# A change to a kernel

A Trainium2 kernel in raw Bass. Each change is traced through the code before it is run; then its result is given, and at the end why.

## The inputs

From the reference program:

~~~python
D_MODEL = 1024
BATCH = 1
SEQ = 256
DEPTH = 2
GRID_W = 64
CTX_LEN = 256
N_MIXERS = 2
N_HEADS = 16
HEAD_DIM = D_MODEL // N_HEADS
NA_KH = 8
NA_KW = 16
NA_QCB = NA_KW
NA_KCB = 2 * NA_KW
WA_KV_HEADS = 4
WA_GROUPS = N_HEADS // WA_KV_HEADS
WA_WINDOW = 128
WA_BLOCK = 128
D_FF = 2816
FFN_RES = 0.5
ROPE_BASE = 10000.0
N_MOD = 9
ALPHA = (2 * DEPTH) ** 0.25
BETA = (8 * DEPTH) ** -0.25
LN_EPS = 1e-5
NEG_INF = -1e30
N_NA_LAYERS = (DEPTH + 1) // 2
N_WA_LAYERS = DEPTH // 2
SGU_HEADS = 4
SGU_HEAD_DIM = 64
SGU_W = SGU_HEADS * SGU_HEAD_DIM
CHUNK = 128
FNET_GROUPS = 4
FNET_GROUP_DIM = 64
FNET_W = FNET_GROUPS * FNET_GROUP_DIM
MLA_HEADS = 4
QK_NOPE_DIM = 128
QK_ROPE_DIM = 64
QK_DIM = QK_NOPE_DIM + QK_ROPE_DIM
V_DIM = 128
Q_LORA = 256
KV_LORA = 128
MLA_W = MLA_HEADS * V_DIM
Q_BLOCK = 128
ROPE_THETA = 10000.0
OFF_U = 0
OFF_V = OFF_U + SGU_W
OFF_F = OFF_V + SGU_W
OFF_Q = OFF_F + FNET_W
OFF_KV = OFF_Q + Q_LORA
OFF_KR = OFF_KV + KV_LORA
N_EXPERTS = 16
EPS = 1e-6
def setup_inputs(seed=0):
    out = dict(first_inputs(seed))
    for name, value in second_inputs(seed + 1).items():
        if name != "x":
            out[name + "_2"] = value
    return out
def setup_inputs(seed=0):
    import zlib
    import numpy as np
    out = dict(_drawn_inputs(seed))
    spreads = {}
    factors = {'ctx': 3.528,
     'b_mod': 7.356,
     'na_rpb': 8.0,
     'wa_sinks': 8.0,
     'ctx_2': 3.392,
     'b_ada_2': 4.233,
     'sgu_norm_2': 8.0,
     'b_sgu_2': 8.0,
     'q_lora_norm_2': 8.0,
     'kv_lora_norm_2': 8.0,
     'q_norm_2': 8.0,
     'k_norm_2': 8.0}
    for name, (base, spread) in spreads.items():
        noise = np.random.default_rng([zlib.crc32(name.encode()), seed]).standard_normal(out[name].shape)
        drawn = base * np.exp(spread * noise) if base else spread * noise
        out[name] = __import__('jax').numpy.asarray(drawn.astype(out[name].dtype))
    for name, factor in factors.items():
        out[name] = (out[name] * factor).astype(out[name].dtype)
    return out
~~~

## The kernel

This version passes the check below. Parts that the changes do not touch are left out, as marked.

~~~python
from contextlib import ExitStack, contextmanager
import numpy as np
import concourse.bass as bass
from concourse import mybir
F32 = mybir.dt.float32
F32R = mybir.dt.float32r
ALU = mybir.AluOpType
ACT = mybir.ActivationFunctionType
AXX = mybir.AxisListType.X
ds = bass.ds
P = 128
D = 1024
KD = D // P
S = 256
C = 256
T = S + C
# ... lines 17 to 19 left out
FF = 2816
FT = FF // P
HALVES = ((0, 12), (12, 10))
# ... lines 23 to 32 left out
RING = 4
AHEAD = 3
UNIT = 1024
# ... lines 36 to 43 left out
    at, out = 0, {}
# ... lines 45 to 55 left out
        at, w = lay[name]
# ... lines 57 to 113 left out
    def value(self, key, more=0):
        return self.n.get(key, 0) + self.var.get(key, 0) + more
    def next(self, key, k=1):
        self.n[key] = self.n.get(key, 0) + k
        return self.sem(key), self.value(key)
    def peek(self, key, more=0):
        return self.sem(key), self.value(key, more)
    def filled(self, b):
        return self.sems[f"bank_ready{b}"], self.value(f"bank_read{b}")
    def mark(self, key, k=1):
        self.last = self.next(key, k)
        return self.last[0], k
    @contextmanager
    def loop(self, eng, reps, strides):
        self.settle(eng)
        before = dict(self.n)
        with eng.Fori(0, reps) as i:
            self.var = {key: i * k for key, k in strides.items()}
            yield i
            self.settle(eng)
        self.var = {}
        for key, n in self.n.items():
            grown = n - before.get(key, 0)
            assert grown == strides.get(key, 0), (key, grown)
            self.n[key] = before.get(key, 0) + grown * reps
# ... lines 139 to 142 left out
SEMS = (
# ... lines 144 to 147 left out
    + ["act", "dve", "pe_passed", "act_passed",
# ... lines 149 to 152 left out
       "small_loaded", "ctx_loaded", "moe_in_ready", "norm_ready", "q_ready", "ya_ready", "logits_moved", "softmax_in", "softmax_exp",
# ... lines 154 to 159 stand in the diff
    base = (nc.sbuf_base + 31) // 32 * 32
    top = [base]
    def at(name, shape, dt, offset):
        return nc.alloc_sbuf_tensor_at(name, shape, dt, offset=offset)
    def new(name, shape, dt=F32):
        t = at(name, shape, dt, top[0])
        top[0] += 4 * int(np.prod(shape[1:]))
        assert top[0] <= nc.sbuf_usable_end, (name, top[0], nc.sbuf_usable_end)
        return t
    raw = new("raw", [P, RING, UNIT])
    whi = new("whi", [P, RING, UNIT], F32R)
    wlo = new("wlo", [P, RING, UNIT], F32R)
    h = new("h", [P, KD, T])
    xin_at = top[0]
    xhi = new("xhi", [P, KD, T], F32R)
    xlo = new("xlo", [P, KD, T], F32R)
    big = top[0]
# ... lines 177 to 187 stand in the diff
    sinks, nsinks = small[:, 8:24], small[:, 24:40]
    KB = 1024
    vrow = at("vrow", [P, 4, P], F32, big)
    xtok = at("xtok", [P, 4, D], F32, big + 2 * KB)
# ... lines 192 to 197 stand in the diff
    kS = at("kS", [P, T], F32, big + 36 * KB)
    vF = at("vF", [P, T], F32, big + 38 * KB)
    vS = at("vS", [P, 4, P], F32, big + 40 * KB)
# ... lines 201 to 236 left out
    def tab(name, *cols):
        at0, w = lay[name]
        return tables[:, at0:at0 + w] if not cols else tables[:, at0 + cols[0]:at0 + cols[1]]
# ... lines 240 to 247 stand in the diff
        bank = [ctx.enter_context(nc.psum_tensor(f"bank{b}", [P, T], F32)) for b in range(8)]
        block = ctx.enter_context(nc.Block())
        BANKS = {f"bank_read{b}": 1 for b in range(8)}
        def heads_pair_plan(wa):
            items, pvs, outs = [], {}, {}
            group = 0
            for qq in range(2 if wa else 1):
                for e in range(2):
                    rows = slice(e * HD, (e + 1) * HD)
                    for g in range(1 if wa else 2):
                        for tt in range(2):
                            t = 2 * g + tt
                            items.append(dict(
                                nk=4 if g == 0 else 2, key0=0 if g == 0 else S,
                                ops=[(qS[rows, qq, t * P:(t + 1) * P], kS[rows, 0 if g == 0 else S:T])],
                                bias=(None if g else (tab("ident"), tab("wa_mask", tt * S, (tt + 1) * S)) if wa
# ... lines 264 to 269 left out
                        pvs.setdefault(m + 1, []).append(dict(
                            nk=items[-1]["nk"], pg=group % 2, v0=v0, vc=vc, out=(rows, cols),
                            new=(e == 0 and g == 0), done=(e == 1 and g == (0 if wa else 1))))
# ... lines 273 to 307 left out
        def _(sp):
            n = Counts(s)
            unit_no = [0]
            def unit(src, width):
                slot = unit_no[0] % RING
                unit_no[0] += 1
                sp.wait_ge(*n.next("split_ready"))
# ... lines 315 to 339 stand in the diff
                    for j in range(4):
                        unit(view[:, :, ds(i * 512 + j * P, P)], 1024)
            sp.wait_ge(*n.next("zeroed"))
# ... lines 343 to 359 left out
            for name in ("ln_g", "ln_b"):
                tile, row, cnt = VEC[name]
                sp.dma_start(vrow[row:row + cnt, tile, :], a[name].rearrange("l j (r c) -> (l j r) c", c=P)).then_inc(s["inputs_loaded"], 16)
            sp.dma_start(sinks, a["wa_sinks"][0].unsqueeze(0).broadcast_to([P, HEADS])).then_inc(s["inputs_loaded"], 16)
            sp.dma_start(tables[:, :], a["tables"]).then_inc(s["inputs_loaded"], 16)
            for g, name in enumerate(("x", "ctx")):
# ... lines 366 to 373 stand in the diff
                        for j in range(4):
                            for part in range(3):
                                unit(w[:, :, ds(i * 512 + (j * P + part * D), P)], 1024)
                    columns(a["na_w_o"][0], KD)
                else:
                    w = a["wa_w_qkv"][0].rearrange("(k p) n -> p k n", p=P)
                    kv = a["wa_kv"].rearrange("(k p) n -> p k n", p=P)
                    with n.loop(sp, 4, dict(split_ready=4)) as i:
                        for part in range(2):
                            unit(kv[:, :, ds(i * 256 + part * P, P)], 1024)
# ... lines 384 to 392 stand in the diff
                unit(a["w_kr"][l].rearrange("(k p) n -> p k n", p=P), 1024)
# ... lines 394 to 400 left out
                def down(e):
# ... lines 402 to 412 left out
        def _(pe):
            n = Counts(s, {"split_ready:use": RING})
            use_no = [0]
            pe.sem_inc(s["units_done"], RING)
            for b in range(8):
                pe.sem_inc(s[f"bank_read{b}"], 1)
            def acquire(b):
                pe.wait_ge(*n.next(f"bank_read{b}:free"))
            def evacuated(b):
                pe.wait_ge(*n.peek(f"bank_read{b}:free", 1))
            def passed():
                pe.sem_inc(s["pe_passed"], 1)
            def unit():
                slot = use_no[0] % RING
                use_no[0] += 1
                pe.wait_ge(*n.next("split_ready:use"))
                return slot
            def mods(nblocks):
                loop = {"split_ready:use": 4, "bank_read0:free": 1, "bank_read4:free": 1}
                with n.loop(pe, nblocks, loop):
                    acquire(0)
                    for q in range(4):
                        slot = unit()
                        for kk in range(2):
                            for part, w in enumerate((whi, wlo)):
                                mm = pe.matmul(bank[0][:, :], cond[:, 2 * q + kk, :], w[:, slot, kk * 512:(kk + 1) * 512],
                                               start=(q + kk + part == 0), stop=(q == 3 and kk == 1 and part == 1))
                        mm.then_inc(s["units_done"], 1)
                    acquire(4)
                    evacuated(0)
                    passed()
                    for j in range(4):
                        mm = pe.transpose(bank[4][:, 4 * j:4 * j + 4], mrow[0:4, j * P:(j + 1) * P], tab("ident")[0:4, 0:4])
                    mm.then_inc(s["bank_ready4"], 1)
            def product(b, slot, kt, k0, hi, lo, cols, first, last, x_wait=False):
                for k in range(kt):
                    if x_wait:
                        pe.wait_ge(*n.next("x_ready"))
                    wh, wl = (w[:, slot, k * P:(k + 1) * P] for w in (whi, wlo))
                    o = bank[b][:, cols]
                    pe.matmul(o, wh, hi[:, k0 + k, cols], start=(first and k == 0), stop=False)
# ... lines 454 to 474 stand in the diff
                for k in range(KD):
                    mm = pe.matmul(bank[4][:, cols], tab("mean_d"), h[:, k, cols], start=(k == 0), stop=(k == KD - 1))
# ... lines 477 to 519 left out
            def out_projection(cols):
                evacuated(7)
                with n.loop(pe, 2, {"split_ready:use": 4, **{f"bank_read{b}:free": 1 for b in range(4)}}):
                    for b in range(4):
                        acquire(b)
                        product(b, unit(), KD, 0, aohi, aolo, cols, True, True)
# ... lines 526 to 530 left out
            for k in range(KD):
                b = 5 + k % 2
                acquire(b)
                for t in range(4):
                    mm = pe.transpose(bank[b][:, t * P:(t + 1) * P], xtok[:, t, k * P:(k + 1) * P], tab("ident"))
                mm.then_inc(s[f"bank_ready{b}"], 1)
            pe.wait_ge(*n.next("cond_ready"))
# ... lines 538 to 545 stand in the diff
                if l == 0:
                    loop = {"split_ready:use": 12, "bank_read0:free": 4, "bank_read1:free": 4, "bank_read2:free": 4,
# ... lines 548 to 562 left out
                else:
                    loop = {"split_ready:use": 4, "bank_read0:free": 1, "bank_read1:free": 1, "bank_read2:free": 1,
                            "bank_read3:free": 1, "bank_read4:free": 4 + 2, "bank_read5:free": 4 + 1, "bank_read6:free": 8 + 1,
                            "bank_read7:free": 2, "p_ready": 8, "q_ready": 3}
                    with n.loop(pe, 4, loop):
# ... lines 568 to 577 left out
                        for j, (b, x) in enumerate(((0, kS[:, LAT]), (2, qS[:, 0, LAT]), (3, qS[:, 1, LAT]))):
# ... lines 579 to 581 left out
                            pe.matmul(bank[rb][:, LAT], tab("rot"), x, start=True, stop=True).then_inc(s[f"bank_ready{rb}"], 1)
                        pe.wait_ge(*n.next("q_ready", 3))
                        pe.wait_ge(*n.peek("bank_read6:free", 1))
# ... lines 585 to 591 stand in the diff
                    acquire(b)
                for j, (lhs, rhs) in enumerate(pairs):
# ... lines 594 to 603 left out
            for k in range(KD):
                b = 4 + k % 2
                acquire(b)
# ... lines 607 to 618 stand in the diff
                for j in range(10):
                    acquire(j % 4)
# ... lines 621 to 799 left out
        def _(act):
# ... lines 801 to 803 left out
            def own():
                if n.last is not None:
                    act.wait_ge(*n.last)
            def passed():
                act.sem_inc(s["act_passed"], 1)
            def split():
# ... lines 810 to 812 left out
                slot = split_no[0] % RING
# ... lines 814 to 817 left out
            def units(k):
                for _ in range(k):
                    split()
                act.wait_ge(*n.next("units_done", k))
            SPLIT4 = {**{f"raw_full{r}": 16 for r in range(RING)}, "units_done:free": 4, "units_done": 4, "hi_ready": 4}
            def strides(times=1, **more):
                return {**{k: x * times for k, x in SPLIT4.items()}, **more}
            def condition(name):
                tile, row, cnt = VEC[name]
                src = vec[:, tile, row:row + 2 * KD].rearrange("p (g k) -> p k g", g=2)
                own()
                act.activation(cs[:, :, :], src, ACT.Silu).then_inc(*n.mark("cs_ready"))
            def mods(nblocks):
                with n.loop(act, nblocks, strides(bank_read0=1, bank_read4=1)):
                    units(4)
                    act.activation(mrow[0:4, :], bank[0][0:4, :], ACT.Copy).then_inc(*n.mark("bank_read0"))
                    n.next("bank_read4")
            def split_input():
# ... lines 836 to 852 stand in the diff
                    act.wait_ge(*n.next("centered"))
                    act.activation(hm[:, k, cols], h[:, k, cols], ACT.Square).then_inc(*n.mark("squared"))
                act.wait_ge(*n.filled(5))
                act.activation(tmp[:, 0, cols], bank[5][:, cols], ACT.Sqrt, bias=eps_ln).then_inc(*n.mark("bank_read5"))
            def attend(plan, out_tile, where=BLOCK1, out_bank=7):
                items, pvs, outs, out_cols = plan
                prob, pT, values, out_hi, out_lo = where
                def exp(m):
# ... lines 861 to 867 left out
                    if it["sink"]:
                        own()
                        passed()
                        act.activation(small[:, 4 + m % 2:5 + m % 2], sinks[:, ds(it["qhead"] + out_tile(0) * 2, 1)], ACT.Exp,
                                       bias=small[:, m % 2:m % 2 + 1]).then_inc(*n.mark("sink_exp"))
# ... lines 873 to 888 left out
            def out_projection():
                with n.loop(act, 2, strides(**{f"bank_read{b}": 1 for b in range(4)})):
                    for b in range(4):
                        units(1)
                        n.next(f"bank_read{b}")
# ... lines 894 to 898 left out
            for _ in range(AHEAD):
                split()
# ... lines 901 to 909 stand in the diff
                    more = {"bank_read0": 4, "bank_read1": 4, "bank_read2": 4, "bank_read4": 16,
                            "bank_read5": 16, "bank_read6": 36, "bank_read7": 4,
# ... lines 912 to 922 left out
                else:
                    more = {"bank_read0": 1, "bank_read1": 1, "bank_read2": 1, "bank_read3": 1, "bank_read4": 6,
                            "bank_read5": 5, "bank_read6": 9, "bank_read7": 2,
                            "max_ready": 8, "ao_hi": 2, "sink_exp": 8}
                    with n.loop(act, 4, strides(1, **more)) as i:
# ... lines 928 to 937 left out
                        n.next("bank_read6")
                        attend(WA, lambda qq: i * 2 + qq)
# ... lines 940 to 946 stand in the diff
                for k in range(KD):
                    act.activation(hm[:, k, cols], h[:, k, cols], ACT.Square).then_inc(*n.mark("squared"))
                act.wait_ge(*n.filled(5))
                act.activation(tmp[:, 0, cols], bank[5][:, cols], ACT.Sqrt, bias=eps_rms).then_inc(*n.mark("bank_read5"))
            def square(j, x, c):
                act.activation(sq[:, j, c], x, ACT.Square).then_inc(*n.mark("squared"))
            def root(b, j, c):
                act.wait_ge(*n.filled(b))
                act.activation(tmp[:, j, c], bank[b][:, c], ACT.Sqrt, bias=eps_rms).then_inc(*n.mark(f"bank_read{b}"))
            def copy(b, dst, src):
# ... lines 957 to 970 stand in the diff
                    units(1)
# ... lines 972 to 1092 left out
        def _(dve):
# ... lines 1094 to 1096 left out
            dve.sem_inc(s["split_ready"], RING)
            def own():
                if n.last is not None:
                    dve.wait_ge(*n.last)
            def split():
# ... lines 1102 to 1104 left out
                slot = split_no[0] % RING
# ... lines 1106 to 1109 left out
            def units(k):
                for _ in range(k):
                    split()
                dve.wait_ge(*n.next("units_done", k))
            def strides(times=1, **more):
                return {"hi_ready": 4 * times, "split_ready": 4 * times, "units_done": 4 * times, **more}
            def condition():
                dve.wait_ge(*n.next("cs_ready"))
                dve.tensor_copy(cond[:, :, 0:2], cs[:, :, :]).then_inc(*n.mark("dve"))
# ... lines 1119 to 1152 stand in the diff
            def scale_residual(cols):
# ... lines 1154 to 1187 stand in the diff
                n.next("bank_read5")
                dve.wait_ge(*n.filled(4))
                own()
                dve.tensor_copy(tmp[:, 1, cols], bank[4][:, cols]).then_inc(*n.mark("bank_read4"))
# ... lines 1192 to 1244 left out
            def rotate(b, x):
                dve.wait_ge(*n.filled(b))
                own()
                dve.tensor_tensor(tmp[:, 1, LAT], bank[b][:, LAT], tab("sin"), ALU.mult).then_inc(*n.mark(f"bank_read{b}"))
                own()
# ... lines 1250 to 1262 stand in the diff
            dve.memset(eps_ln, LN_EPS).then_inc(*n.mark("dve"))
            dve.memset(eps_rms, RMS_EPS).then_inc(*n.mark("dve"))
            dve.wait_ge(*n.filled(4))
            own()
            dve.tensor_copy(vec[:, :, :], bank[4][:, :].rearrange("p (j c) -> p j c", c=P)).then_inc(*n.mark("bank_read4"))
# ... lines 1268 to 1276 left out
            for _ in range(AHEAD):
                split()
# ... lines 1279 to 1289 stand in the diff
                            "max_ready": 32, "p_ready": 32, "dve": 32, "ao_hi": 4}
                    with n.loop(dve, 2, strides(3, **more)) as i:
# ... lines 1292 to 1295 left out
                            dve.tensor_copy(kS[:, :], bank[1][:, :]).then_inc(*n.mark("bank_read1"))
# ... lines 1297 to 1299 left out
                            dve.tensor_copy(vS[:, :, :], bank[6][:, :].rearrange("p (t c) -> p t c", c=P)).then_inc(*n.mark("bank_read6"))
                            attend(NA, lambda qq: i * 4 + f)
                else:
                    more = {"bank_read0": 1, "bank_read1": 1, "bank_read2": 1, "bank_read3": 1, "bank_read4": 6,
# ... lines 1304 to 1306 left out
                    with n.loop(dve, 4, strides(1, **more)) as i:
# ... lines 1308 to 1310 left out
                        dve.wait_ge(*n.filled(6))
                        own()
                        dve.tensor_copy(vS[:, :, 0:HD], bank[6][:, :].rearrange("p (t c) -> p t c", c=P)[:, :, 0:HD])\
                            .then_inc(*n.mark("bank_read6"))
                        for j, (b, x) in enumerate(((0, kS[:, LAT]), (2, qS[:, 0, LAT]), (3, qS[:, 1, LAT]))):
# ... lines 1316 to 1327 stand in the diff
                dve.wait_ge(*n.next("bank_read5"))
                own()
                dve.reciprocal(tmp[:, 1, cols], tmp[:, 0, cols]).then_inc(*n.mark("dve"))
                for k in range(KD + 1):
# ... lines 1332 to 1341 stand in the diff
            def copy(b, dst, src, key=None):
                dve.wait_ge(*n.filled(b))
# ... lines 1344 to 1352 left out
            for name in ("qn", "qr"):
                own()
                dve.tensor_scalar(v(name), v(name), QK_DIM ** -0.5, None, ALU.mult).then_inc(*n.mark("dve"))
            own()
            dve.sem_inc(*n.mark("h_ready"))
# ... lines 1358 to 1371 stand in the diff
                for j in range(3):
# ... lines 1373 to 1427 left out
                more = 1 if ctx_too else 0
# ... lines 1429 to 1436 stand in the diff
                    n.next(f"bank_read{b}", nt)
# ... lines 1438 to 1502 left out
                    dve.tensor_tensor(tmp[0:64, 1, :], bank[0][0:64, :], tmp[0:64, 0, :], ALU.add).then_inc(*n.mark("bank_read0"))
# ... lines 1504 to 1510 left out
                    dve.tensor_tensor(tmp[0:64, 2, :], bank[1][0:64, :], tmp[0:64, 2, :], ALU.add).then_inc(*n.mark("bank_read1"))
# ... lines 1512 to 1539 left out
                down()
# ... lines 1541 to 1547 stand in the diff
                for half in range(2):
                    b = 4 + half
                    dve.wait_ge(*n.filled(b))
                    own()
                    dve.tensor_copy(outT[:, t, half * 512:(half + 1) * 512], bank[b][:, :]).then_inc(*n.mark(f"bank_read{b}"))
# ... lines 1553 to 1555 left out
        def _(pool):
            n = Counts(s, BANKS)
# ... lines 1558 to 1563 stand in the diff
                    pool.wait_ge(*n.peek("bank_read7"))
# ... lines 1565 to 1623 left out
~~~

## The check

Each version is built for the chip and then run in the instruction-level simulator with its race detector on. The run must end, and the outputs must be finite and agree with the reference within bounds. A version can fail by a data race, a semaphore race, a deadlock, NaN or inf, wrong values, a read of memory that it has not written, or a refusal by the build. The simulator fills memory that was never written with NaN and refuses most reads of bytes that still belong to an earlier tile. The race detector takes semaphore waits and drains, with what follows from them, as order. Queue order serves between TensorE's matmuls and transposes, except in the row-tile case below; on another engine it does not order a compute instruction's write after an earlier compute instruction's read, whatever the distance. It also counts as data races, when nothing orders them, two engines on one PSUM bank and 32-partition quadrant, reads included; two matmuls from different row tiles of one tiling mode into one bank and quadrant; and two Pool instructions in which different Q7 cores both read or both write the same 16 partitions, the cores being counted from each operand's start partition. A wait on an engine's compute instruction covers its earlier compute instructions. Most reads of SBUF or PSUM bytes last written under another tensor's name are refused, padding included.

## Change 1, to the kernel above

~~~diff
--- before.py
+++ after.py
@@ -154,6 +154,18 @@
        "slots_ready", "slots_used", "est_hi", "est_ready", "gate_low", "gate_in", "gate_ready", "up_low", "hid_ready", "hidT_hi",
        "y_low", "y_stored", "y_free", "y_loaded"]
 )
+FIRST_BLOCKS = 6
+RIDERS = (12, 18, 12, 12)
+def ffn_loops(blocks):
+    done = 0
+    for half, (_, nf) in enumerate(HALVES):
+        for kind, reps in (("up", nf // 2), ("down", KD // 2)):
+            take = min(blocks - done, reps)
+            if take:
+                yield kind, half, 0, take, done
+                done += take
+            if reps > take:
+                yield kind, half, take, reps - take, None
 N_LOADS = DEPTH + 4 + 2 + 1 + 2 + 1 + 6 + 4
 def build(nc, a, out):
     lay, _ = table_layout()
@@ -177,11 +189,10 @@
     top[0] += 64 * 1024
     tables = new("tables", [P, table_layout()[1]])
     vec = new("vec", [P, 4, P])
-    mod = new("mod", [P, 72, 2])
+    mod = new("mod", [P, 3, 72, 2])
     cs = new("cs", [P, KD, 2])
     cond = new("cond", [P, KD, P], F32R)
     tmp = new("tmp", [P, 4, T])
-    mrow = tmp[:, 0, :]
     mt = new("mt", [P, 16])
     small = new("small", [P, 64])
     eps_ln, eps_rms = small[:, 61:62], small[:, 62:63]
@@ -192,6 +203,7 @@
     hhi = at("hhi", [P, 12, T], F32R, big)
     hlo = at("hlo", [P, 12, T], F32R, big + 24 * KB)
     hm = at("hm", [P, KD, T], F32, big + 48 * KB)
+    mrow = at("mrow", [P, 512], F32, big + 48 * KB)
     aohi = at("aohi", [P, KD, T], F32R, big)
     aolo = at("aolo", [P, KD, T], F32R, big + 16 * KB)
     qS = at("qS", [P, 2, T], F32, big + 32 * KB)
@@ -240,8 +252,9 @@
     def v(name, i=0, n=None):
         tile, row, cnt = VEC[name]
         return vec[:, tile, row + i:row + i + (cnt - i if n is None else n)]
-    def mcol(j, k, g):
-        return mod[:, j * KD + k, g:g + 1]
+    MOD_IN = (0, 1, 0, 2)
+    def mcol(m, j, k, g):
+        return mod[:, MOD_IN[m], j * KD + k, g:g + 1]
     SHIFT1, SCALE1, GATE1, SHIFT2, SCALE2, GATE2, SHIFT3, SCALE3, GATE3 = range(9)
     with ExitStack() as ctx:
         s = {name: ctx.enter_context(nc.semaphore(name)) for name in SEMS}
@@ -315,25 +328,30 @@
                 kt, cols = src.shape[1], src.shape[2]
                 dst = raw[:, slot, 0:kt * cols].rearrange("p (k c) -> p k c", k=kt)
                 sp.dma_start(dst, src).then_inc(s[f"raw_full{slot}"], 16)
+            def blocks_of(w):
+                return w.rearrange("(q k p) n -> q p k n", k=2, p=P)
             def mods(w, nblocks):
-                view = w.rearrange("(q k p) n -> q p k n", k=2, p=P)
+                view = blocks_of(w)
                 with n.loop(sp, nblocks, dict(split_ready=4)) as i:
                     for q in range(4):
                         unit(view[q][:, :, ds(i * 512, 512)], 1024)
-            def up_down(w_in, w_out):
+            def up_down(w_in, w_out, blocks, w, first):
                 wi = w_in.rearrange("(k p) n -> p k n", p=P)
                 wo = w_out.rearrange("(k p) n -> p k n", p=P)
-                for f0, nf in HALVES:
-                    with n.loop(sp, nf // 2, dict(split_ready=4)) as i:
-                        for f in range(2):
-                            for part in range(2):
-                                unit(wi[:, :, ds(i * 256 + ((f0 + f) * P + part * FF), P)], 1024)
-                    k = nf // 2
-                    with n.loop(sp, KD // 2, dict(split_ready=4)) as i:
-                        for d in range(2):
-                            for part in range(2):
-                                k0 = f0 + part * k
-                                unit(wo[:, k0:k0 + k, ds(i * 256 + d * P, P)], k * P)
+                view = blocks_of(w)
+                for kind, half, start, reps, m in ffn_loops(blocks):
+                    f0, nf = HALVES[half]
+                    with n.loop(sp, reps, dict(split_ready=4 if m is None else 8)) as i:
+                        for q in range(4):
+                            if m is not None:
+                                unit(view[q][:, :, ds(i * 512 + (first + m) * 512, 512)], 1024)
+                            if kind == "up":
+                                f, part = q // 2, q % 2
+                                unit(wi[:, :, ds(i * 256 + ((f0 + 2 * start + f) * P + part * FF), P)], 1024)
+                            else:
+                                d, part = q // 2, q % 2
+                                k0 = f0 + part * (nf // 2)
+                                unit(wo[:, k0:k0 + nf // 2, ds(i * 256 + (2 * start + d) * P, P)], nf // 2 * P)
             def columns(w, tiles):
                 view = w.rearrange("(k p) n -> p k n", p=P)
                 with n.loop(sp, tiles // 4, dict(split_ready=4)) as i:
@@ -366,8 +384,11 @@
                 sp.dma_start(xtok[:, 2 * g:2 * g + 2, :],
                              a[name][0].rearrange("(t p) d -> p t d", p=P)).then_inc(s["inputs_loaded"], 16)
             for l in range(DEPTH):
-                mods(a["w_mod"][l], 18)
-                up_down(a["ffn_w_in"][l, 0], a["ffn_w_out"][l, 0])
+                if l == 0:
+                    mods(a["w_mod"][0], FIRST_BLOCKS)
+                    up_down(a["ffn_w_in"][0, 0], a["ffn_w_out"][0, 0], RIDERS[0], a["w_mod"][0], FIRST_BLOCKS)
+                else:
+                    up_down(a["ffn_w_in"][1, 0], a["ffn_w_out"][1, 0], RIDERS[2], a["w_ada_2"][0], 0)
                 if l == 0:
                     w = a["na_w_qkv"][0].rearrange("(k p) n -> p k n", p=P)
                     with n.loop(sp, 2, dict(split_ready=12)) as i:
@@ -384,9 +405,8 @@
                         for q in range(2):
                             unit(w[:, :, ds(i * 256 + q * P, P)], 1024)
                     columns(a["wa_w_o"][0], KD)
-                up_down(a["ffn_w_in"][l, 1], a["ffn_w_out"][l, 1])
+                up_down(a["ffn_w_in"][l, 1], a["ffn_w_out"][l, 1], RIDERS[2 * l + 1], a["w_ada_2"][1] if l else a["w_mod"][1], 0)
             for l in range(DEPTH):
-                mods(a["w_ada_2"][l], 12)
                 w = a["w_in_2"][l].rearrange("(k p) n -> p k n", p=P)
                 for j in range(9):
                     unit(w[:, :, j * P:(j + 1) * P], 1024)
@@ -454,21 +474,48 @@
                     pe.matmul(o, wh, lo[:, k0 + k, cols], start=False, stop=False)
                     mm = pe.matmul(o, wl, hi[:, k0 + k, cols], start=False, stop=(last and k == kt - 1))
                 mm.then_inc(s["units_done"], 1)
-            def up_down(cols):
+            def mod_unit(q):
+                if q == 0:
+                    acquire(6)
+                slot = unit()
+                for kk in range(2):
+                    for part, w in enumerate((whi, wlo)):
+                        mm = pe.matmul(bank[6][:, :], cond[:, 2 * q + kk, :], w[:, slot, kk * 512:(kk + 1) * 512],
+                                       start=(q + kk + part == 0), stop=(q == 3 and kk == 1 and part == 1))
+                mm.then_inc(s["units_done"], 1)
+            def mod_turn():
+                acquire(7)
+                evacuated(6)
+                passed()
+                for j in range(4):
+                    mm = pe.transpose(bank[7][:, 4 * j:4 * j + 4], mrow[0:4, j * P:(j + 1) * P], tab("ident")[0:4, 0:4])
+                    if j == 0:
+                        mm.then_inc(s["bank_ready6"], 1)
+                mm.then_inc(s["bank_ready7"], 1)
+            def up_down(cols, blocks):
                 for k in range(KD):
                     pe.wait_ge(*n.next("x_ready"))
-                for half, (f0, nf) in enumerate(HALVES):
-                    loop = {"split_ready:use": 4, **{f"bank_read{b}:free": 1 for b in range(4)}}
-                    with n.loop(pe, nf // 2, loop):
-                        for b in range(4):
-                            acquire(b)
-                            product(b, unit(), KD, 0, xhi, xlo, cols, True, True)
-                    pe.wait_ge(*n.next("hidden_ready", nf))
-                    with n.loop(pe, KD // 2, {"split_ready:use": 4, "bank_read0:free": 1, "bank_read1:free": 1}):
-                        for b in range(2):
-                            acquire(b)
-                            for part in range(2):
+                for kind, half, start, reps, m in ffn_loops(blocks):
+                    nf = HALVES[half][1]
+                    m = m is not None
+                    if kind == "down" and start == 0:
+                        pe.wait_ge(*n.next("hidden_ready", nf))
+                    used = [0, 1, 2, 3] if kind == "up" else [0, 1]
+                    loop = {"split_ready:use": 8 if m else 4, **{f"bank_read{b}:free": 1 for b in used + [6, 7] * m}}
+                    with n.loop(pe, reps, loop):
+                        for q in range(4):
+                            if m:
+                                mod_unit(q)
+                            if kind == "up":
+                                acquire(q)
+                                product(q, unit(), KD, 0, xhi, xlo, cols, True, True)
+                            else:
+                                b, part = q // 2, q % 2
+                                if part == 0:
+                                    acquire(b)
                                 product(b, unit(), nf // 2, part * (nf // 2), hhi, hlo, cols, part == 0, part == 1)
+                        if m:
+                            mod_turn()
             def layer_norm(cols):
                 pe.wait_ge(*n.next("h_ready"))
                 acquire(4)
@@ -538,8 +585,11 @@
             for l in range(DEPTH):
                 ctx_too = l < DEPTH - 1
                 cols = slice(0, T) if ctx_too else LAT
-                mods(18)
-                up_down(slice(0, T))
+                if l == 0:
+                    mods(FIRST_BLOCKS)
+                else:
+                    pe.wait_ge(*n.next("cond_ready"))
+                up_down(slice(0, T), RIDERS[2 * l])
                 layer_norm(slice(0, T))
                 for k in range(KD):
                     pe.wait_ge(*n.next("x_ready"))
@@ -585,7 +635,7 @@
                         attend(WA)
                 out_projection(cols)
                 layer_norm(cols)
-                up_down(cols)
+                up_down(cols, RIDERS[2 * l + 1])
                 layer_norm(cols)
             def small_product(b, pairs, o=slice(0, T), rows=slice(0, P), acq=True, ready=True):
                 if acq:
@@ -607,12 +657,10 @@
                 for t in range(2):
                     mm = pe.transpose(bank[b][:, t * P:(t + 1) * P], xtok[:, t, k * P:(k + 1) * P], tab("ident"))
                 mm.then_inc(s[f"bank_ready{b}"], 1)
-            pe.wait_ge(*n.next("cond_ready"))
             for l in range(DEPTH):
                 ctx_too = l < DEPTH - 1
                 cols = slice(0, T) if ctx_too else LAT
                 tts = range(4 if ctx_too else 2)
-                mods(12)
                 rms_stat(slice(0, T))
                 for k in range(KD):
                     pe.wait_ge(*n.next("x_ready"))
@@ -836,17 +884,26 @@
                 for k in range(KD):
                     act.wait_ge(*n.next("hm_ready"))
                     act.activation(xhi[:, k, :], hm[:, k, :], ACT.Copy).then_inc(*n.mark("xhi_ready"))
-            def up_down(cols):
-                for f0, nf in HALVES:
-                    with n.loop(act, nf // 2, strides(**{f"bank_read{b}": 1 for b in range(4)})):
+            def mod_row():
+                act.activation(mrow[0:4, :], bank[6][0:4, :], ACT.Copy).then_inc(*n.mark("bank_read6"))
+                n.next("bank_read7")
+            def up_down(cols, blocks):
+                for kind, half, start, reps, m in ffn_loops(blocks):
+                    m = m is not None
+                    used = [0, 1, 2, 3] if kind == "up" else [0, 1]
+                    with n.loop(act, reps, strides(1 + m, **{f"bank_read{b}": 1 for b in used + [6, 7] * m})):
                         for f in range(2):
-                            units(2)
-                            act.activation(tmp[:, f, cols], bank[2 * f][:, cols], ACT.Silu).then_inc(*n.mark(f"bank_read{2 * f}"))
-                            n.next(f"bank_read{2 * f + 1}")
-                    with n.loop(act, KD // 2, strides(bank_read0=1, bank_read1=1)):
-                        for b in range(2):
-                            units(2)
-                            n.next(f"bank_read{b}")
+                            if m and f:
+                                units(3)
+                                mod_row()
+                                units(1)
+                            else:
+                                units(4 if m else 2)
+                            if kind == "up":
+                                act.activation(tmp[:, f, cols], bank[2 * f][:, cols], ACT.Silu).then_inc(*n.mark(f"bank_read{2 * f}"))
+                                n.next(f"bank_read{2 * f + 1}")
+                            else:
+                                n.next(f"bank_read{f}")
             def layer_norm(cols):
                 n.next("bank_read4")
                 for k in range(KD):
@@ -901,9 +958,12 @@
             for l in range(DEPTH):
                 ctx_too = l < DEPTH - 1
                 cols = slice(0, T) if ctx_too else LAT
-                mods(18)
+                if l == 0:
+                    mods(FIRST_BLOCKS)
+                else:
+                    condition("c_2")
                 split_input()
-                up_down(slice(0, T))
+                up_down(slice(0, T), RIDERS[2 * l])
                 layer_norm(slice(0, T))
                 split_input()
                 if l == 0:
@@ -940,7 +1000,7 @@
                 out_projection()
                 layer_norm(cols)
                 split_input()
-                up_down(cols)
+                up_down(cols, RIDERS[2 * l + 1])
                 layer_norm(cols)
             def rms_stat(cols):
                 act.wait_ge(*n.next("h_ready"))
@@ -957,14 +1017,12 @@
                 act.wait_ge(*n.filled(b))
                 act.activation(dst, src, ACT.Copy).then_inc(*n.mark(f"bank_read{b}"))
             n.next("h_ready", 7)
-            condition("c_2")
             for b in (4, 5):
                 n.next(f"bank_read{b}", 4)
             for l in range(DEPTH):
                 ctx_too = l < DEPTH - 1
                 cols = slice(0, T) if ctx_too else LAT
                 tts = range(4 if ctx_too else 2)
-                mods(12)
                 rms_stat(slice(0, T))
                 split_input()
                 for j in range(10):
@@ -1119,34 +1177,37 @@
                 own()
                 dve.tensor_tensor(cond[:, :, 2:4], cs[:, :, :], cond[:, :, 0:2].bitcast(F32), ALU.subtract)\
                     .then_inc(*n.mark("cond_ready"))
-            def mods(nblocks, bias, plus_one, halved):
+            def mod_columns(b, m, j):
+                dve.wait_ge(*n.filled(b))
+                own()
+                dve.tensor_copy(mt[:, :], bank[b][:, 0:16]).then_inc(*n.mark(f"bank_read{b}"))
+                own()
+                four = mt[:, :].rearrange("p (j r) -> p j r", r=4)
+                dve.tensor_tensor(mod[:, MOD_IN[m], ds(j * 4, 4), :], four[:, :, 0:2], four[:, :, 2:4], ALU.add).then_inc(*n.mark("dve"))
+            def mods(nblocks):
                 with n.loop(dve, nblocks, strides(bank_read0=1, bank_read4=1, dve=1)) as i:
                     units(4)
                     n.next("bank_read0")
-                    dve.wait_ge(*n.filled(4))
-                    dve.tensor_copy(mt[:, :], bank[4][:, 0:16]).then_inc(*n.mark("bank_read4"))
-                    own()
-                    four = mt[:, :].rearrange("p (j r) -> p j r", r=4)
-                    dve.tensor_tensor(mod[:, ds(i * 4, 4), :], four[:, :, 0:2], four[:, :, 2:4], ALU.add).then_inc(*n.mark("dve"))
-                w = 4 * nblocks
-                dve.tensor_tensor(mod[:, 0:w, :], mod[:, 0:w, :], bias.unsqueeze(2).broadcast_to([P, w, 2]), ALU.add).then_inc(*n.mark("dve"))
-                for j in plus_one:
-                    own()
-                    x = mod[:, j * KD:(j + 1) * KD, :]
-                    dve.tensor_scalar(x, x, 1.0, None, ALU.add).then_inc(*n.mark("dve"))
-                for j in halved:
-                    own()
-                    x = mod[:, j * KD:(j + 1) * KD, :]
-                    dve.tensor_scalar(x, x, 0.5, None, ALU.mult).then_inc(*n.mark("dve"))
+                    mod_columns(4, 0, i)
+            def finish_mods(m, first, blocks, bias, plus_one=(), halved=()):
+                x = mod[:, MOD_IN[m], 4 * first:4 * (first + blocks), :]
+                b = bias[:, 4 * first:4 * (first + blocks)]
+                own()
+                dve.tensor_tensor(x, x, b.unsqueeze(2).broadcast_to([P, 4 * blocks, 2]), ALU.add).then_inc(*n.mark("dve"))
+                for js, op, by in ((plus_one, ALU.add, 1.0), (halved, ALU.mult, 0.5)):
+                    for j in js:
+                        own()
+                        x = mod[:, MOD_IN[m], j * KD:(j + 1) * KD, :]
+                        dve.tensor_scalar(x, x, by, None, op).then_inc(*n.mark("dve"))
             def low(k):
                 dve.wait_ge(*n.next("xhi_ready"))
                 dve.tensor_tensor(xlo[:, k, :], hm[:, k, :], xhi[:, k, :].bitcast(F32), ALU.subtract).then_inc(*n.mark("x_ready"))
-            def modulate(shift, scale):
+            def modulate(m, shift, scale):
                 for k in range(KD + 1):
                     if k < KD:
                         for g, cols in enumerate(GROUPS):
                             own()
-                            dve.tensor_scalar(hm[:, k, cols], h[:, k, cols], mcol(scale, k, g), mcol(shift, k, g),
+                            dve.tensor_scalar(hm[:, k, cols], h[:, k, cols], mcol(m, scale, k, g), mcol(m, shift, k, g),
                                               ALU.mult, ALU.add).then_inc(*n.mark("hm_ready" if g else "dve"))
                     if k:
                         low(k - 1)
@@ -1154,34 +1215,41 @@
                 for k in range(KD):
                     own()
                     dve.tensor_scalar(h[:, k, cols], h[:, k, cols], ALPHA, None, ALU.mult).then_inc(*n.mark("dve"))
-            def residual(b, gate, k, cols):
+            def residual(b, m, gate, k, cols):
                 groups = GROUPS if cols.stop == T else (LAT,)
                 for g, gc in enumerate(groups):
                     own()
                     x = h[:, ds(k, 1), gc]
                     last = g == len(groups) - 1
-                    dve.scalar_tensor_tensor(x, bank[b][:, gc].unsqueeze(1), mod[:, ds(gate * KD + k, 1), g], x, ALU.mult, ALU.add)\
+                    dve.scalar_tensor_tensor(x, bank[b][:, gc].unsqueeze(1), mod[:, MOD_IN[m], ds(gate * KD + k, 1), g], x, ALU.mult, ALU.add)\
                         .then_inc(*n.mark(f"bank_read{b}" if last else "dve"))
-            def up_down(cols, gate):
+            def up_down(cols, m, gate, blocks, to, first):
                 scale_residual(cols)
                 more = 1 if cols.stop == T else 0
-                for f0, nf in HALVES:
-                    with n.loop(dve, nf // 2, strides(dve=2, hidden_ready=2, **{f"bank_read{b}": 1 for b in range(4)})) as i:
+                for kind, half, start, reps, block in ffn_loops(blocks):
+                    rides = block is not None
+                    used = [0, 1, 2, 3] if kind == "up" else [0, 1]
+                    own_steps = 2 if kind == "up" else 2 * more
+                    with n.loop(dve, reps, strides(1 + rides, dve=own_steps + rides, hidden_ready=2 if kind == "up" else 0,
+                                                   **{f"bank_read{b}": 1 for b in used + [6, 7] * rides})) as i:
                         for f in range(2):
-                            units(2)
+                            units(4 if rides else 2)
+                            if rides and f:
+                                n.next("bank_read6")
+                            if kind == "down":
+                                residual(f, m, gate, i * 2 + (2 * start + f), cols)
+                                continue
                             dve.wait_ge(*n.next(f"bank_read{2 * f}"))
                             dve.tensor_tensor(tmp[:, 2 + f, cols], tmp[:, f, cols], bank[2 * f + 1][:, cols], ALU.mult)\
                                 .then_inc(*n.mark(f"bank_read{2 * f + 1}"))
                             own()
                             x = tmp[:, 2 + f, cols].unsqueeze(1)
-                            dve.tensor_copy(hhi[:, ds(i * 2 + f, 1), cols], x).then_inc(*n.mark("dve"))
+                            hi, lo = (y[:, ds(i * 2 + (2 * start + f), 1), cols] for y in (hhi, hlo))
+                            dve.tensor_copy(hi, x).then_inc(*n.mark("dve"))
                             own()
-                            dve.tensor_tensor(hlo[:, ds(i * 2 + f, 1), cols], x, hhi[:, ds(i * 2 + f, 1), cols].bitcast(F32),
-                                              ALU.subtract).then_inc(*n.mark("hidden_ready"))
-                    with n.loop(dve, KD // 2, strides(dve=2 * more, bank_read0=1, bank_read1=1)) as i:
-                        for b in range(2):
-                            units(2)
-                            residual(b, gate, i * 2 + b, cols)
+                            dve.tensor_tensor(lo, x, hi.bitcast(F32), ALU.subtract).then_inc(*n.mark("hidden_ready"))
+                        if rides:
+                            mod_columns(7, to, i + (first + block))
                 own()
                 dve.sem_inc(*n.mark("h_ready"))
             def layer_norm(cols, l, j):
@@ -1250,13 +1318,13 @@
                 dve.tensor_tensor(x, x, tab("cos"), ALU.mult).then_inc(*n.mark("dve"))
                 own()
                 dve.tensor_tensor(x, x, tmp[:, 1, LAT], ALU.add).then_inc(*n.mark("q_ready"))
-            def out_projection(cols):
+            def out_projection(cols, m):
                 scale_residual(cols)
                 more = 1 if cols.stop == T else 0
                 with n.loop(dve, 2, strides(dve=4 * more, **{f"bank_read{b}": 1 for b in range(4)})) as i:
                     for b in range(4):
                         units(1)
-                        residual(b, GATE2, i * 4 + b, cols)
+                        residual(b, m, GATE2, i * 4 + b, cols)
                 own()
                 dve.sem_inc(*n.mark("h_ready"))
             dve.memset(cond[:, :, :].bitcast(F32), 0.0).then_inc(*n.mark("dve"))
@@ -1279,11 +1347,19 @@
             for l in range(DEPTH):
                 ctx_too = l < DEPTH - 1
                 cols = slice(0, T) if ctx_too else LAT
-                mods(18, v(f"b_mod{l}"), (SCALE1, SCALE2, SCALE3), (GATE1, GATE3))
-                modulate(SHIFT1, SCALE1)
-                up_down(slice(0, T), GATE1)
+                if l == 0:
+                    mods(FIRST_BLOCKS)
+                    finish_mods(0, 0, FIRST_BLOCKS, v("b_mod0"), (SCALE1,), (GATE1,))
+                    modulate(0, SHIFT1, SCALE1)
+                    up_down(slice(0, T), 0, GATE1, RIDERS[0], 0, FIRST_BLOCKS)
+                    finish_mods(0, FIRST_BLOCKS, RIDERS[0], v("b_mod0"), (SCALE2, SCALE3), (GATE3,))
+                else:
+                    condition()
+                    modulate(1, SHIFT1, SCALE1)
+                    up_down(slice(0, T), 1, GATE1, RIDERS[2], 2, 0)
+                    finish_mods(2, 0, RIDERS[2], v("b_ada", 0, 48), (1, 4))
                 layer_norm(slice(0, T), l, 0)
-                modulate(SHIFT2, SCALE2)
+                modulate(l, SHIFT2, SCALE2)
                 if l == 0:
                     more = {"bank_read0": 4, "bank_read1": 4, "bank_read2": 4, "bank_read4": 16,
                             "bank_read5": 16, "bank_read6": 36, "bank_read7": 4,
@@ -1316,12 +1392,16 @@
                             rb = 4 + j % 2
                             rotate(rb, x)
                         attend(WA, lambda qq: i * 2 + qq)
-                out_projection(cols)
+                out_projection(cols, l)
                 layer_norm(cols, l, 1)
-                modulate(SHIFT3, SCALE3)
-                up_down(cols, GATE3)
+                modulate(l, SHIFT3, SCALE3)
+                up_down(cols, l, GATE3, RIDERS[2 * l + 1], 2 * l + 1, 0)
+                if l == 0:
+                    finish_mods(1, 0, RIDERS[1], v("b_mod1"), (SCALE1, SCALE2, SCALE3), (GATE1, GATE3))
+                else:
+                    finish_mods(3, 0, RIDERS[3], v("b_ada", 48, 48), (1, 4))
                 layer_norm(cols, l, 2)
-            def rms_modulate(shift, scale, cols, split_too):
+            def rms_modulate(m, shift, scale, cols, split_too):
                 own()
                 dve.sem_inc(*n.mark("h_ready"))
                 groups = [(g, c) for g, c in enumerate(GROUPS) if c.start < cols.stop]
@@ -1332,10 +1412,10 @@
                     if k < KD:
                         for g, c in groups:
                             own()
-                            dve.scalar_tensor_tensor(hm[:, k, c], h[:, k, c], mcol(scale, k, g), tmp[:, 1, c], ALU.mult, ALU.mult)\
+                            dve.scalar_tensor_tensor(hm[:, k, c], h[:, k, c], mcol(m, scale, k, g), tmp[:, 1, c], ALU.mult, ALU.mult)\
                                 .then_inc(*n.mark("dve"))
                             own()
-                            dve.tensor_scalar(hm[:, k, c], hm[:, k, c], mcol(shift, k, g), None, ALU.add)\
+                            dve.tensor_scalar(hm[:, k, c], hm[:, k, c], mcol(m, shift, k, g), None, ALU.add)\
                                 .then_inc(*n.mark("dve" if (g, c) != groups[-1] else "hm_ready" if split_too else "moe_in_ready"))
                     if k and split_too:
                         low(k - 1)
@@ -1358,14 +1438,12 @@
             for k in range(KD):
                 b = 4 + k % 2
                 copy(b, h[:, k, CTX], bank[b][:, 0:S])
-            condition()
             for l in range(DEPTH):
                 ctx_too = l < DEPTH - 1
                 cols = slice(0, T) if ctx_too else LAT
                 tts = range(4 if ctx_too else 2)
                 nt = len(tts)
-                mods(12, v("b_ada", l * 48, 48), (1, 4), ())
-                rms_modulate(0, 1, slice(0, T), True)
+                rms_modulate(2 + l, 0, 1, slice(0, T), True)
                 for j in range(10):
                     units(1)
                     n.next(f"bank_read{j % 4}")
@@ -1429,8 +1507,8 @@
                 with n.loop(dve, 2, strides(dve=4 * more, **{f"bank_read{b}": 1 for b in range(4)})) as i:
                     for b in range(4):
                         units(1)
-                        residual(b, 2, i * 4 + b, cols)
-                rms_modulate(3, 4, cols, False)
+                        residual(b, 2 + l, 2, i * 4 + b, cols)
+                rms_modulate(2 + l, 3, 4, cols, False)
                 copy(4, tmp[0:N_EXP, 0, cols], bank[4][0:N_EXP, cols])
                 copy(5, aff[:, 0:nt, :], bank[5][:, 0:nt * N_EXP].rearrange("p (t e) -> p t e", e=N_EXP))
                 for b in (6, 7):
@@ -1541,7 +1619,7 @@
                 for k in range(KD):
                     b = 4 + k % 4
                     dve.wait_ge(*n.filled(b))
-                    residual(b, 5, k, cols)
+                    residual(b, 2 + l, 5, k, cols)
                 own()
                 dve.sem_inc(*n.mark("h_ready"))
             for t in range(2):
@@ -1558,6 +1636,7 @@
             pool.memset(vrow[:, :, :], 0.0).then_inc(s["zeroed"], 1)
             pool.wait_ge(*n.next("inputs_loaded", N_LOADS * 16))
             pool.wait_ge(*n.next("x_ready", 2 * KD))
+            n.next("bank_read7", RIDERS[0])
             rpb = a["rpb"]
             with n.loop(pool, 2, dict(bank_read7=4, bias_loaded=8 * 64, bias_ready=8)) as i:
                 for f in range(4):
~~~

### Trace

1. The diff, hunk by hunk.
- Constants: `FIRST_BLOCKS = 6`, `RIDERS = (12, 18, 12, 12)`, and `ffn_loops`, which cuts the up and down loops into riding and plain parts.
- `mod` grows to `[P, 3, 72, 2]`; `mrow` stops being `tmp[:, 0, :]` and becomes its own tensor at `big + 48 * KB`, where `hm` starts.
- `mcol` gains `m`, with `MOD_IN = (0, 1, 0, 2)`.
- SP: `up_down` interleaves modulation units; most `mods` calls go.
- PE: `mod_unit` (bank 6), `mod_turn` (bank 7, `bank_ready6`, `bank_ready7`, `pe_passed`); the `cond_ready` wait moves to block 1, layer 1.
- ACT: `mod_row` writes `mrow` from bank 6; `condition("c_2")` moves.
- DVE: `mod_columns`, `finish_mods`, `m` passed through; `condition()` moves.
- Pool: `n.next("bank_read7", RIDERS[0])`.

2. `ffn_loops` by hand. The parts have 6, 4, 5, 4 trips, 19 in all. With 12 blocks: up0 rides 6 (blocks 0-5), down0 rides 4 (6-9), up1 rides 2 (10-11), then up1 plain from start 2 for 3 trips, down1 plain. With 18: 6, 4, 5, then down1 rides 3 (15-17) and runs 1 plain trip from start 3. The `hidden_ready` wait fires only at `start == 0`, once per half. `hhi` indices in the plain up1 part are 4..9, below `nf = 10`; residual indices of the last down trip are 6, 7. Columns of `w_mod[0]` end at (6+11+1)·512 = 9216 = 9·1024. All in range.

3. Unit order in a riding trip. SP sends mod0, w0, mod1, w1, mod2, w2, mod3, w3; PE consumes the same order. ACT at `f = 0` takes `units(4)` (w0, w1 done, in an up trip banks 0 and 1), at `f = 1` `units(3)` ends on mod3, the `stop` of bank 6, then `mod_row`, then `units(1)`. DVE takes 4 and 4. The ACT call `units(4)` splits four units before waiting, with `RING = 4`, `AHEAD = 3`; the old `mods` loop with `units(4)` has that shape, and each split needs only the unit four earlier, already split. No cycle arises here.

4. Bank counters. PE acquires 6 and 7 once per riding trip; ACT marks `bank_read6` and counts 7; DVE counts 6 and marks 7. `filled(b)` compares `bank_ready{b}` with the `bank_read{b}` count, so `bank_ready6` must rise once per trip: the `j == 0` transpose does that, and `bank_ready7` rides on `j == 3`. `mods` does not raise `bank_ready0` in the printed lines, but bank 0 is untouched by this change. Pool adds 12 before its `peek("bank_read7")`, matching the 12 riders ahead of the first attention; later Pool code is left out. `pe_passed` gains increments; no wait on it is printed, and `mods` raised it once per block before, at other positions in the stream.

5. Slots of `mod`. Does an early write to slot 0 destroy live values? `m = 2` maps to slot 0 and is written during layer 1's first FFN; slot 0 (`m = 0`) is last read by layer 0's third residual, earlier on DVE with `own()` chains between. `m = 1` is slot 1, `m = 3` slot 2. In layer 0 the riders fill rows 24..71 while `GATE1` reads rows 16..23, which `finish_mods(0, 0, 6)` completed. `SCALE1` is rows 8..15, inside the first 24. These are disjoint.

6. `cond`. It is rewritten by `condition()` at layer 1; its last readers are the `w_mod[1]` riders in layer 0's second FFN, whose `units_done` DVE has waited on. ACT's rewrite of `cs` follows waits on DVE's later marks. PE waits `cond_ready` before the first `c_2` rider, which closes the read side.

7. `mrow` against `hhi`, `hlo`. `hhi` covers big+0..24 KiB, `hlo` 24..48 KiB, `hm` 48..64 KiB. `mrow` is 512·4 = 2048 bytes at 48..50 KiB: it equals `hm[:, 0, :]` and misses the hidden tiles. The growth of `mod` is 1152 bytes; the total cannot be formed.

8. `mrow` against `hm` in time. `hm[:, 0]` is read by ACT `split_input` and DVE `low(0)`, which marks `x_ready`. PE waits on eight `x_ready` before the loops, and ACT's `mod_row` follows `units(3)` on PE's matmuls, so the write comes after both reads. After the FFN, ACT writes `hm[:, k, cols]` in `layer_norm` after `centered`, which follows DVE's wait on `bank_ready7`, raised by the last transpose reading `mrow`. The next read of `hm[:, 0, cols]` follows that Square write under the name `hm`. In layer 1 with `cols = LAT`, `hm[:, 0, CTX]` on partitions 0..3 keeps the name `mrow`; `modulate` and `rms_modulate(…, slice(0, T))` write both groups before `split_input` reads `hm[:, k, :]`. That name check closes.

9. The first `mods(FIRST_BLOCKS)` now writes `mrow` inside `big`, over whatever lies at 48..50 KiB at start. `vrow` is at 0..2 KiB, `xtok` at 2..18 KiB; neither reaches it. PE reads `mrow[0:4]` after ACT writes `mrow[0:4, :]`. `tables`-like tensors in the left-out lines 201-236 cannot be placed.

10. `mrow` from trip to trip. ACT's `mod_row` in trip i+1 overwrites what PE's transposes of trip i read. It follows `units_done` of a mod matmul issued after those transposes; the Trainium skill, TensorE: Matmul & The Clock Gate, states that matmuls complete in program order, so the wait covers them. PE's read follows `evacuated(6)`. ACT reading bank 6 overlaps no PE write there: the next `acquire(6)` waits on the mark.

11. `mt` and `mod` on DVE. `mod_columns` has `own()` before the copy and before the add; the prior read of `mt` is followed by marked and waited instructions or by the loop's `settle`. `finish_mods` starts with `own()`. Stride `dve = own_steps + rides`: up gives 2 copies plus 1, down gives `2 * more` plus 1, as counted. `hidden_ready = 0` in down trips matches no growth. Bank 7 is read on 128 partitions after `filled(7)`, and PE's next write waits `acquire(7)`.

12. Attention scratch. Does a persistent tensor, such as Pool's bias tile, sit at big+48 KiB during an FFN? Pool starts after `2 * KD` `x_ready`, past the first FFN, and `hm` already occupies those bytes between phases; the declarations are left out.

13. Removed blocks. Block 2 lost `mods(12)` and the `cond_ready` wait. `mods` acquired banks 0 and 4 symmetrically on all engines, so counts stay matched. ACT's `rms_stat` still waits on `h_ready`; `n.next("h_ready", 7)` is unchanged, as no `h_ready` mark was added or removed. `condition("c_2")` reads `vec`, written long before.

14. Weighing. Counters agree across the four engines, slots are disjoint, and no printed line leaves an access unordered. The riskiest new access is `mod_row` writing `mrow` over `hm[:, 0]`, closed by PE's `pe.wait_ge(*n.next("x_ready"))` loop and ACT's `units(3)`. The remaining risk lies in possible unseen users of `pe_passed` and Pool's later counts. The version is expected to pass.

Verdict before the run: it passes the check (chance of passing: 66 in 100).

### Result

The version passed the check.

## Why change 1 passed

A near version deadlocked:

~~~text
DeadlockException: Deadlock detected!
simulate(): machine quiescent with 6 timeline(s) still parked — deadlock:
  Core 0: ACT waits for DVE, DVE waits for PE, PE waits for ACT.
  The program has branches, so an instruction said to be still to come may never run.
  Core 0: ACT is stuck at I-18735 (FusedRegOps, just before kernel.py:921): max_ready (Sem141) is 0 and must be >= 1. DVE I-12870 (TensorReduce, kernel.py:1280) would add 1, but comes 3 instructions after I-12861, where DVE is stuck; 63 more instructions would add to it.
[cut]
~~~

From that version to this one:

~~~diff
--- before.py
+++ after.py
@@ -490,4 +490,6 @@
                 for j in range(4):
                     mm = pe.transpose(bank[7][:, 4 * j:4 * j + 4], mrow[0:4, j * P:(j + 1) * P], tab("ident")[0:4, 0:4])
+                    if j == 0:
+                        mm.then_inc(s["bank_ready6"], 1)
                 mm.then_inc(s["bank_ready7"], 1)
             def up_down(cols, blocks):
~~~

The riding trips add one `acquire(6)` on PE and one `n.mark("bank_read6")` on ACT per trip. Later consumers wait through `filled(b)`, which the code defines as `bank_ready{b}` reaching the `bank_read{b}` count. That is the deciding rule, and it comes from the code: every added count of `bank_read6` needs one increment of `bank_ready6`, even though ACT's `mod_row` itself waits only on `units_done`. The lines `if j == 0: mm.then_inc(s["bank_ready6"], 1)` in `mod_turn` supply it, once per trip.

Without them `bank_ready6` is short by `RIDERS[0]` = 12 when the first attention begins. The near version's message shows the cycle ACT to DVE to PE to ACT: ACT waits for `max_ready` at 0, and DVE is stuck at I-12861, three instructions before the reduce I-12870. The message is cut and does not name DVE's semaphore; it is likely the `filled(6)` wait ahead of `dve.tensor_copy(vS[:, :, :], bank[6]...)`, whose wait line is left out for this layer.

The other exposed place is `mrow` over `hm[:, 0, :]`. PE's eight `x_ready` waits and ACT's `units(3)` order its write after the reads of `hm`. The pass is a simulator result; no chip run is shown.

The trace in hindsight. The forecast was right. Step 4 decided it: it derived that `bank_ready6` must rise once per trip and named the `j == 0` transpose.

Step 12 holds on a recount: the 16 `x_ready` marks include the second `modulate`, which comes after the first FFN. Step 4 is false in "bank 0 is untouched by this change": the `mods` blocks that acquire bank 0 fall from 60 (18 + 18 + 12 + 12) to 6. Its "`pe_passed` gains increments" holds only for the new site in `mod_turn`: the 6 blocks and 54 riders raise it 60 times, as the 60 blocks did before. Neither slip touches the verdict.

Steps 4, 9 and 12 rested on left-out lines (possible waiters of `pe_passed`, Pool's later counts, declarations inside `big`), and step 7 formed no space total. The pass settles these doubts for the simulator.

To carry over. When a change adds uses of a PSUM bank whose ready and read semaphores are compared by count, check that each added read count has a matching ready increment, even where the new consumer waits on a different semaphore.
